# A change to a kernel

A Trainium2 kernel in raw Bass. Each change is traced through the code before it is run; then its result is given, and at the end why.

## The inputs

From the reference program:

~~~python
D_MODEL = 2048
BATCH = 1
SEQ = 256
DEPTH = 1
N_MEM = 256
NORM_EPS = 1e-6
SSD_WIDTH = D_MODEL // 2
SSD_HEAD_DIM = 64
SSD_HEADS = SSD_WIDTH // SSD_HEAD_DIM
SSD_GROUPS = 2
SSD_HEADS_PER_GROUP = SSD_HEADS // SSD_GROUPS
SSD_STATE = 128
SSD_CONV = 4
SSD_CHUNK = 128
SSD_CONV_DIM = SSD_WIDTH + 2 * SSD_GROUPS * SSD_STATE
SSD_IN = SSD_WIDTH + SSD_CONV_DIM + SSD_HEADS
RWKV_WIDTH = D_MODEL - SSD_WIDTH
RWKV_HEAD_DIM = 64
RWKV_HEADS = RWKV_WIDTH // RWKV_HEAD_DIM
RWKV_DECAY_RANK = 96
RWKV_AAA_RANK = 96
RWKV_GATE_RANK = 256
RWKV_IN = 3 * RWKV_WIDTH + RWKV_DECAY_RANK + RWKV_AAA_RANK + RWKV_GATE_RANK
RWKV_LN_EPS = 64e-5
MIX_WIDTH = SSD_WIDTH + RWKV_WIDTH
D_IN = SSD_IN + RWKV_IN
XATTN_HEADS = 4
XATTN_HEAD_DIM = D_MODEL // XATTN_HEADS
D_FF = 4 * D_MODEL
N_Q_HEADS = 16
N_KV_HEADS = 2
HEAD_DIM = 64
Q_PER_KV = N_Q_HEADS // N_KV_HEADS
WINDOW = 128
BLOCK = 128
ATTN_WIDTH = N_Q_HEADS * HEAD_DIM
KV_WIDTH = N_KV_HEADS * HEAD_DIM
SSM_GROUP = 16
def setup_inputs(seed=0):
    out = dict(first_inputs(seed))
    for name, value in second_inputs(seed + 1).items():
        if name != "x":
            out[name + "_2"] = value
    return out
def setup_inputs(seed=0):
    import zlib
    import numpy as np
    out = dict(_drawn_inputs(seed))
    spreads = {}
    factors = {'ssd_conv_b': 5.883,
     'ssd_norm_g': 4.377,
     'rwkv_w2': 6.392,
     'rwkv_a0': 3.647,
     'rwkv_k_k': 4.021,
     'rwkv_k_a': 2.707,
     'rwkv_ln_w': 7.649,
     'rwkv_ln_b': 8.0,
     'norm_x_g': 8.0,
     'norm_mem_g': 8.0,
     'norm_ffn_g': 2.973,
     'attn_norm_g_2': 6.805,
     'b_in_2': 4.392,
     'attn_sinks_2': 17.051,
     'ssm_a_re_2': 64.0,
     'ssm_a_im_2': 30.192,
     'ssm_log_dt_2': 37.48,
     'ssm_b_re_2': 41.376,
     'ssm_b_im_2': 46.216,
     'ssm_c_re_2': 42.456,
     'ssm_c_im_2': 42.584,
     'b_glu_2': 8.0,
     'ffn_norm_g_2': 3.642,
     'conv_b_2': 5.382,
     'final_norm_g_2': 7.755}
    for name, (base, spread) in spreads.items():
        noise = np.random.default_rng([zlib.crc32(name.encode()), seed]).standard_normal(out[name].shape)
        drawn = base * np.exp(spread * noise) if base else spread * noise
        out[name] = __import__('jax').numpy.asarray(drawn.astype(out[name].dtype))
    for name, factor in factors.items():
        out[name] = (out[name] * factor).astype(out[name].dtype)
    return out
~~~

## The kernel

This version passes the check below. Parts that the changes do not touch are left out, as marked.

~~~python
from contextlib import ExitStack
from dataclasses import dataclass
import numpy as np
import concourse.bass as bass
from concourse import mybir
F32 = mybir.dt.float32
F32R = mybir.dt.float32r
I32 = mybir.dt.int32
ACT = mybir.ActivationFunctionType
ALU = mybir.AluOpType
AX = mybir.AxisListType
P = 128
T = 256
D = 2048
KT = D // P
EPS = 1e-6
UNIT = 256
SCRATCH = 1024
BASE = 128 + SCRATCH
LINE = 512
ACT_AT = 160
PART_AT = ACT_AT + 64
CK = 4
RING = 4
RW = 1024 // P
# ... lines 26 to 31 left out
U_TILES = C0 + 2
RANK = 96
DT_ROW = RANK
NH = 16
Q = 128
NCH = T // Q
LEVELS = 7
# ... lines 39 to 44 stand in the diff
FT2 = FF2 // P
ST = 16
QT = ST // 4
# ... lines 48 to 56 left out
def constants():
# ... lines 58 to 62 left out
    parts = [i == j, i < j, i <= j, i > j, i >= 0 * j, (i // 64) == (j // 64), (i // 16) == (j // 16),
# ... lines 64 to 69 left out
        self.at, self.n = {}, 0
    def add(self, name, cols):
        self.at[name] = (self.n, cols)
# ... lines 73 to 138 left out
class Stream:
    def __init__(self, nc, stack, dram):
        self.nc, self.dram = nc, dram
        def sb(name, shape, dt=F32):
            return stack.enter_context(nc.sbuf_tensor(name, shape, dt))
        def sem(name):
            return stack.enter_context(nc.semaphore(name))
        self.x = sb("x", [P, KT, T])
        at = BASE + KT * T * 4
        room = sb("a0_room", [P, (ACT_AT - at) % LINE // 4])
        self.a0 = sb("a0", [P, KT, 2, T], F32R)
# ... lines 150 to 158 left out
        room = sb("stage_room", [P, (ACT_AT - at) % LINE // 4])
        self.acc = stack.enter_context(nc.psum_tensor("acc", [P, 4, 512], F32))
        self.work = stack.enter_context(nc.psum_tensor("work", [P, 4, 512], F32))
        self.s_raw = [sem(f"raw_loaded{i}") for i in range(RING)]
        self.s_hi = sem("high_split")
        self.s_lo = sem("low_split")
# ... lines 165 to 184 left out
    def par(self, name, i=None, n=1):
        at, cols = PARAMS.at[name]
        if i is None:
            return self.prm[:, at:at + cols]
        return self.prm[:, at + i:at + i + n] if isinstance(i, int) else self.prm[:, bass.ds(i + at, n)]
    def gain(self, g, i):
        if isinstance(g, str):
            return self.par(g, i)
        return g[:, i:i + 1] if isinstance(i, int) else g[:, bass.ds(i, 1)]
    def ring(self, stack, tag, parts=True):
# ... lines 195 to 202 stand in the diff
        room = sb("end_room", [P, (LINE - 128) // 4])
        self.ta = sb("ta", [P, 2, T])
        self.tb = sb("tb", [P, 2, 2, T + 4])
        if not parts:
            return
        self.th = sb("th", [P, 2, 2, T])
        self.tq = sb("tq", [P, 2, T])
    def phase(self, name, w, units, nc_, body, act, kind, **kw):
        ph = Phase(name, self.dram.get(w), units, nc_, body, act, kind, **kw)
        k = KINDS[kind]
        t = self.total
        ph.base = dict(t)
        ph.k = k
# ... lines 216 to 237 left out
    def sp(self, eng, ph, skip=0):
        def step(v, j):
            for k in range(ph.nc):
                c = (v - j) * ph.nc + (j * ph.nc + k)
                if not (isinstance(c, int) and c < skip):
                    self.load(eng, ph, c, j * ph.nc + k)
        self.loop(eng, ph, step)
    def load(self, eng, ph, c, n):
# ... lines 246 to 254 stand in the diff
            def step(v, j, ph=ph, last=last):
                first = emit if ph is phs[0] and isinstance(v, int) else None
                if ph.lead:
# ... lines 258 to 282 left out
    def act_split(self, eng, ph, v, j, emit=None, squares=None):
# ... lines 284 to 290 left out
    def act_chunk(self, eng, ph, v, j, k):
        c0 = ph.base["c"]
        n = j * ph.nc + k
        slot = (c0 + n) % RING
        eng.wait_ge(self.s_raw[slot], (v - j) * ph.nc * (16 // RING) + 16 * ((c0 + n) // RING + 1))
        at_least(eng, self.s_used, (v - j) * ph.nc + (c0 + n - RING + 1))
        eng.activation(self.hi[:, slot, :], self.raw[:, slot, :], ACT.Copy).then_inc(self.s_hi, 1)
# ... lines 298 to 307 left out
    def emit_low(self, eng, ph, pv):
        eng.wait_ge(self.s_ehigh, ph.base["emits"] * KT // 2 + pv + 1)
# ... lines 310 to 313 left out
    def act_finish(self, eng, ph, v, s):
# ... lines 315 to 337 left out
        elif kind == "z":
            eng.activation(pair(ph.out, v, ph.t0), self.tb[:, s, :, 3:3 + T], ACT.Silu).then_inc(done, 1)
# ... lines 340 to 348 left out
    def dve(self, eng, phs, aside=None, at=None, emit=None, last=None, finish=True, beside=None):
        at = at or phs[-1]
        for ph in phs:
# ... lines 352 to 376 left out
    def split_low(self, eng, ph, v, j, k):
        n = j * ph.nc + k
        slot = (ph.base["c"] + n) % RING
        eng.wait_ge(self.s_hi, (v - j) * ph.nc + (ph.base["c"] + n + 1))
        eng.tensor_tensor(self.lo[:, slot, :], self.raw[:, slot, :],
                          self.hi[:, slot, :].bitcast(F32), ALU.subtract).then_inc(self.s_lo, 1)
    def evacuate(self, eng, ph, v, s):
# ... lines 384 to 389 left out
        steps = [0]
        def link(ins):
            steps[0] += 1
            ins.then_inc(self.s_link, 1)
            eng.wait_ge(self.s_link, v * k.links + (b["links"] + steps[0]))
# ... lines 395 to 482 left out
    def gained_low(self, eng, ph, v):
        eng.wait_ge(self.s_ghigh, v + (ph.base["gain"] + 1))
# ... lines 485 to 491 left out
        for ph in phs:
# ... lines 493 to 499 left out
        if ph.kind in ("gained", "sumsq"):
# ... lines 501 to 515 left out
    def pe(self, eng, phs, beside=None):
        for ph in phs:
# ... lines 518 to 524 left out
    def unit(self, eng, ph, v, j, beside=None):
# ... lines 526 to 530 left out
        for k in range(ph.nc):
# ... lines 532 to 534 left out
            slot = (b["c"] + n) % RING
            eng.wait_ge(self.s_lo, (v - j) * ph.nc + (b["c"] + n + 1))
            if isinstance(v, int) and v == 0 and ph.after:
                if self.emitted(ph):
                    eng.wait_ge(self.s_elow, ph.after.base["emits"] * KT // 2 + 2 * (k + 1))
                elif ph.after.kind == "gained":
                    eng.wait_ge(self.s_glow, ph.after.base["gain"] + 2 * (k + 1))
                else:
                    eng.wait_ge(self.s_pool, ph.after.base["pool"] + 2 * (k + 1))
            for t in range(2):
                out = self.acc[:, s, t * T:(t + 1) * T]
                for q in range(CK):
                    kt = CK * k + q
# ... lines 548 to 563 left out
    def sum_squares(self, eng, ph):
        if self.emitted(ph):
            if ph.x_ready:
                ph.x_ready(eng)
            eng.wait_ge(self.s_esq, (ph.after.base["emits"] + 1) * KT // 2)
# ... lines 569 to 574 left out
        eng.wait_ge(self.s_pool, ph.base["pool"])
# ... lines 576 to 583 left out
def semaphores(nc, stack):
    taken = []
    def release():
        nc.clear_and_free_semaphores(taken)
        nc.all_engine_barrier()
    stack.callback(release)
    def sem(name):
        taken.append(nc.alloc_semaphore(name=name))
        return taken[-1]
    return sem
class Link:
    def __init__(self, eng, s):
        self.eng, self.s, self.n = eng, s, 0
# ... lines 597 to 604 left out
def rwkv_prepare(nc, dram, s, u, b, low, lw):
    with ExitStack() as st:
        sem = semaphores(nc, st)
# ... lines 608 to 613 left out
        xs = alloc(nc, st, "xs", [P, 32, 16])
        tmp = alloc(nc, st, "tmp16", [P, 2, 16, 16])
        f1, kk, bb, kr, vt, bt, kt, sfac, xpk, zpk = (b[n] for n in (
# ... lines 617 to 634 left out
        hat, kht, scd, evd, eva, tts = (sem(n) for n in (
            "b_and_k_ready", "k_hat_ready", "blocks_scored", "blocks_by_vector", "blocks_by_scalar", "hats_turned"))
        slot = lambda psum, i: psum[:, i // 2, (i % 2) * T:(i % 2 + 1) * T]
# ... lines 638 to 645 left out
        with nc.Block() as block:
            @block.tensor
            def _(eng):
# ... lines 649 to 679 left out
                for c, bank in enumerate((s.work, s.acc)):
# ... lines 681 to 689 left out
                    ins.then_inc(scd, 1)
# ... lines 691 to 699 left out
            def _(eng):
# ... lines 701 to 716 left out
                eng.activation(f2[:], f1[:], ACT.Exp, scale=E_HALF).then_inc(ps, 1)
                eng.wait_ge(ps, 1)
                eng.activation(f1[:], f1[:], ACT.Exp, scale=-E_HALF)
                eng.activation(sfac[:], karg[:], ACT.Exp, scale=-E_HALF).then_inc(ex, 1)
# ... lines 721 to 723 left out
                for c in range(NCH):
                    eng.wait_ge(scd, c + 1)
# ... lines 726 to 730 left out
            def _(eng):
# ... lines 732 to 779 left out
                eng.tensor_tensor(v, v, s.acc[:].rearrange("p a b -> p (a b)"), ALU.mult).then_inc(bvr, 1)
                eng.tensor_tensor(chunks(k), chunks(k), f2[:, :, 1:Q + 1], ALU.mult).then_inc(kht, 1)
                for c in range(NCH):
                    eng.wait_ge(scd, c + 1)
# ... lines 784 to 806 left out
def rwkv_chunks(nc, dram, s, u, b, low, lw):
    FIRST = 4
    NL = LEVELS - FIRST
    with ExitStack() as st:
        sem = semaphores(nc, st)
# ... lines 812 to 815 left out
        sp = b["f1"][:].rearrange("p a q -> p (a q)")[:, 0:RW * P].rearrange("p (j h n) -> p j h n", h=2, n=64)
        bb, kr, vt, bt, kt, sfac, xpk, zpk = (b[n] for n in ("bb", "kr", "vt", "bt", "kt", "sfac", "xpk", "zpk"))
# ... lines 818 to 834 left out
        with nc.Block() as block:
            @block.sync
            def _(eng):
                eng.dma_start(low[:], dram["g2"]).then_inc(lw, 16)
            @block.gpsimd
            def _(eng):
                for m in range(4):
                    for gi in range(2):
                        it = 2 * m + gi
                        at_least(eng, ur, it - 1)
                        one, mask = block_diagonal(zpk, it)
                        eng.tensor_tensor(split(zm[:, gi]), one, mask, ALU.mult).then_inc(zz, 1)
                    for q in range(FIRST, LEVELS - 1):
                        for gi in range(2):
                            it = 2 * m + gi
                            n = NL * 2 * m + 2 * (q - FIRST) + gi
                            if q == FIRST:
                                eng.wait_ge(mk, 2 * it + 1)
                            at_least(eng, pr, n - 1)
                            eng.tensor_tensor(lt[:, gi], ab[:, gi, :, 0, :], tops(f"lev{q}"), ALU.mult).then_inc(ltr, 1)
            @block.vector
            def _(eng):
                eng.memset(sp, 0.0).then_inc(sw, 1)
# ... lines 858 to 899 left out
            def _(eng):
# ... lines 901 to 928 left out
            def _(eng):
                for m in range(4):
# ... lines 931 to 997 left out
                    for gi in range(2):
# ... lines 999 to 1009 left out
                        if c == 0:
                            for j, hh, h in heads(it):
                                hd = 2 * j + hh
                                out = banks[gi][64 * hh:64 * hh + 64, 2, 64 * (h % 2):64 * (h % 2) + 64]
                                cols = slice(64 * hd, 64 * hd + 64)
# ... lines 1015 to 1024 stand in the diff
        flat = lambda t: t.rearrange("p a t -> p (a t)")
        y, bonus = u[:, R0:R0 + RW, :], u[:, V0:V0 + RW, :]
        bones = s.const("half_ones")
        ms, md, sq, vs, ro, iv, vb, gs, fin, hi, lk = (sem(n) for n in (
            "mean_sums", "centred", "centred_squared", "variance_sums",
            "deviation_ready", "deviation_inverse", "deviation_back", "gate_product", "mixed", "mixed_high",
# ... lines 1031 to 1036 stand in the diff
                    eng.matmul(s.work[:, q, :], bones, flat(y)[:, 512 * q:512 * q + 512],
                               start=True, stop=True).then_inc(ms, 1)
                for j in range(RW):
                    eng.wait_ge(sq, j // 2 + 1)
                    ins = eng.matmul(s.acc[0:16, 0, 0:T], s.const("sel")[:, 16 * j:16 * j + 16], kk[:, j, :],
                                     start=j == 0, stop=j == RW - 1)
                ins.then_inc(vs, 1)
                eng.wait_ge(lw, 48)
# ... lines 1045 to 1057 left out
            def _(eng):
                for q in range(4):
                    cols = slice(512 * q, 512 * q + 512)
                    eng.wait_ge(md, q + 1)
                    eng.activation(flat(kk[:])[:, cols], flat(yv[:])[:, cols], ACT.Square).then_inc(sq, 1)
                eng.wait_ge(vs, 1)
                eng.activation(inv[:], s.acc[0:16, 0, 0:T], ACT.Sqrt, scale=1.0 / 64,
                               bias=s.eps[0:16, 1:2]).then_inc(ro, 1)
                for h in range(2):
                    eng.wait_ge(fin, h + 1)
                    eng.activation(s.a0[:, RW + 4 * h:RW + 4 * h + 4, 0, :], yv[:, 4 * h:4 * h + 4, :],
                                   ACT.Copy).then_inc(hi, 1)
            @block.vector
            def _(eng):
# ... lines 1072 to 1093 left out
                                      s.work[:, 2 * h:2 * h + 2, :].rearrange("p a b -> p (a b)"),
                                      ALU.mult).then_inc(fin, 1)
                for h in range(2):
                    eng.wait_ge(hi, h + 1)
# ... lines 1098 to 1111 stand in the diff
        dtt, da, ax, ex, rz, z2, pl = (alloc(nc, st, n, [P, NCH, NH]) for n in (
            "dtt", "da", "ax", "ex", "rz", "z2", "pl"))
        ea = alloc(nc, st, "ea", [P, NH])
        dec = alloc(nc, st, "dec", [P, NH])
        self.s, self.wr = s, wr
        xdt = u[:, 2 * RW:3 * RW, :].rearrange("p a t -> p (a t)").rearrange("p (c n) -> p c n", c=NCH)
# ... lines 1118 to 1134 left out
        self.low = sem("ssd_low")
# ... lines 1136 to 1207 left out
        def scalar(eng):
# ... lines 1209 to 1241 left out
            for g in range(2):
                eng.wait_ge(outr, 3 + g)
                eng.activation(s.a0[:, 4 * g:4 * g + 4, 0, :], ys[:, 4 * g:4 * g + 4, :], ACT.Copy).then_inc(hir, 1)
# ... lines 1245 to 1251 left out
        def vector(eng):
# ... lines 1253 to 1258 left out
            raw = s.work[:, 0, 0:2 * P].rearrange("p (c n) -> p c n", c=NCH)[:, :, DT_ROW:DT_ROW + NH]
# ... lines 1260 to 1337 left out
            for g in range(2):
# ... lines 1339 to 1341 left out
                eng.tensor_tensor(s.a0[:, h, 1, :], ys[:, h, :], s.a0[:, h, 0, :].bitcast(F32),
                                  ALU.subtract).then_inc(self.low, 1)
        self.tensor, self.scalar, self.pool, self.vector = tensor, scalar, pool, vector
class MemoryNorm:
    def __init__(self, dram, s, vx, kx, scan, sem):
        self.dram, self.s, self.scan = dram, s, scan
# ... lines 1348 to 1354 left out
    def sp(self, eng, q):
        if q == 0:
            eng.wait_ge(self.scan.low, 2)
        n = KT * T // 4
        eng.dma_start(self.flat[:, q * n:(q + 1) * n], self.dram["mem"][:, q * n:(q + 1) * n]).then_inc(self.loaded[q], 16)
# ... lines 1360 to 1364 left out
    def act(self, eng, v):
        s = self.s
        if v in (0, 1):
            for q in (2 * v, 2 * v + 1):
                eng.wait_ge(self.loaded[q], 16)
                eng.activation(self.sq[:, 4 * q:4 * q + 4, :], self.mem[:, 4 * q:4 * q + 4, :],
                               ACT.Square).then_inc(self.squared, 1)
        if v == 4:
            eng.wait_ge(self.summed, 1)
            eng.activation(self.root, s.work[:, 0, 0:T], ACT.Sqrt, scale=1.0 / D, bias=s.eps[:, 0:1]).then_inc(self.rooted, 1)
        if v in (6, 7):
            for kt in range(KT // 2 * (v - 6), KT // 2 * (v - 5)):
                if kt % 4 == 0:
                    eng.wait_ge(self.scaled, kt // 4 + 1)
                ins = eng.activation(s.a0[:, kt, 0, :], self.mem[:, kt, :], ACT.Copy, scale=s.par("norm_mem_g", kt))
            ins.then_inc(self.high, 1)
    def dve(self, eng, v):
# ... lines 1382 to 1390 left out
        if v in (6, 7):
            eng.wait_ge(self.high, v - 5)
            for kt in range(KT // 2 * (v - 6), KT // 2 * (v - 5)):
                ins = eng.scalar_tensor_tensor(out=s.a0[:, kt, 1, :], in0=self.mem[:, kt, :],
                                               scalar=s.par("norm_mem_g", kt), in1=s.a0[:, kt, 0, :].bitcast(F32),
                                               op0=ALU.mult, op1=ALU.subtract)
            ins.then_inc(self.low, 1)
    def pool(self, eng):
        linked = Link(eng, self.link)
        eng.wait_ge(self.squared, 4)
# ... lines 1401 to 1414 stand in the diff
                h, t = i // 2, i % 2
                for d in range(4):
                    ins = eng.matmul(bank(i)[:, 0:T], qx[:, 4 * h + d, t * P:(t + 1) * P], kx[:, 4 * h + d, :],
                                     start=d == 0, stop=d == 3)
                ins.then_inc(scd, 1)
# ... lines 1420 to 1440 left out
        def _(eng):
            for i in range(8):
                eng.wait_ge(mxd, i + 1)
                eng.activation(pe_[:, i, :], bank(i)[:, 0:T], ACT.Exp, bias=mx[:, i:i + 1], scale=scale,
                               accum_out=sm[:, i:i + 1]).then_inc(exd, 1)
            for h in range(XH):
                eng.wait_ge(trd, h + 1)
                eng.activation(pt[:, h].rearrange("p m q -> p (m q)"), bank(h), ACT.Copy).then_inc(cpd, 1)
            for n in range(8):
                eng.wait_ge(pvd, n + 1)
                eng.activation(a1[:, 2 * n:2 * n + 2, 0, :], bank(4 + n % 4).rearrange("p (a t) -> p a t", a=2),
                               ACT.Copy).then_inc(hid, 1)
        @block.vector
        def _(eng):
            link = Link(eng, lk)
            for i in range(8):
                eng.wait_ge(scd, i + 1)
                link(eng.tensor_reduce(mx[:, i:i + 1], bank(i)[:, 0:T], AX.X, ALU.max))
                eng.tensor_scalar(mx[:, i:i + 1], mx[:, i:i + 1], -scale, None, ALU.mult).then_inc(mxd, 1)
            for i in range(8):
                eng.wait_ge(exd, i + 1)
                link(eng.reciprocal(sm[:, i:i + 1], sm[:, i:i + 1]))
                eng.tensor_scalar(pe_[:, i, :], pe_[:, i, :], sm[:, i:i + 1], None, ALU.mult).then_inc(nrd, 1)
            for n in range(8):
                eng.wait_ge(hid, n + 1)
                eng.tensor_tensor(a1[:, 2 * n:2 * n + 2, 1, :], bank(4 + n % 4).rearrange("p (a t) -> p a t", a=2),
                                  a1[:, 2 * n:2 * n + 2, 0, :].bitcast(F32), ALU.subtract).then_inc(lod, 1)
def stream_block(nc, s, phs):
    with nc.Block() as block:
        @block.sync
        def _(eng):
            for ph in phs:
                s.sp(eng, ph)
        @block.scalar
        def _(eng):
            s.act(eng, phs)
        @block.vector
        def _(eng):
            s.dve(eng, phs)
        @block.gpsimd
        def _(eng):
            s.pool(eng, phs)
# ... lines 1483 to 1492 stand in the diff
        a1 = alloc(nc, st, "a1", [P, KT, 2, T], F32R)
        with ExitStack() as qkv:
            qx, kx = (alloc(nc, qkv, n, [P, KT, T]) for n in ("qx", "kx"))
            vx = alloc(nc, qkv, "vx", [P, 2, D])
# ... lines 1497 to 1502 stand in the diff
                memory = MemoryNorm(dram, s, vx, kx, scan, sem)
                k = s.phase("wk", "wk", 8, 4, 2, s.a0, "plain", out=kx, ready=lambda eng: eng.wait_ge(memory.low, 2))
                v = s.phase("wv", "wv", 8, 4, 2, s.a0, "tok", out=vx)
                phs = [ws, q, k, v]
# ... lines 1507 to 1513 stand in the diff
                                memory.sp(eng, c - 4)
                        s.sp(eng, ws, skip=8)
                        for ph in phs[1:]:
                            s.sp(eng, ph)
                    @block.scalar
                    def _(eng):
                        scan.scalar(eng)
                        s.act(eng, phs, beside=(q, memory.act))
                    @block.vector
                    def _(eng):
                        scan.vector(eng)
                        s.dve(eng, phs, last=wr, beside=(q, memory.dve))
                    @block.gpsimd
                    def _(eng):
                        scan.pool(eng)
                        s.pool(eng, [ws])
                        memory.pool(eng)
                    @block.tensor
                    def _(eng):
                        for n in range(wr.units):
                            s.unit(eng, wr, n, n, beside=scan.tensor)
                        s.pe(eng, phs, beside=(q, memory.pe))
            with ExitStack() as xs:
# ... lines 1537 to 1544 stand in the diff
        sm, rt, rs, nm = (sem(g + n) for n in ("_sum", "_root", "_rstd", "_normed"))
        @block.tensor
        def _(eng):
            for t in range(2):
                ins = eng.matmul(s.work[:, 3, 0:T], s.const("ones"), s.sq[:, t, :], start=t == 0, stop=t == 1)
            ins.then_inc(sm, 1)
        @block.scalar
        def _(eng):
            eng.wait_ge(sm, 1)
            eng.activation(s.root[:], s.work[:, 3, 0:T], ACT.Sqrt, scale=1.0 / D, bias=s.eps[:, 0:1]).then_inc(rt, 1)
        @block.vector
        def _(eng):
            eng.wait_ge(rt, 1)
            eng.reciprocal(s.rstd[:], s.root[:]).then_inc(rs, 1)
            eng.wait_ge(rs, 1)
            for kt in range(KT):
                eng.scalar_tensor_tensor(out=s.x[:, kt, :], in0=s.x[:, kt, :], scalar=s.par(g, kt), in1=s.rstd[:],
                                         op0=ALU.mult, op1=ALU.mult).then_inc(nm, 1)
        if out_dram is not None:
            @block.sync
            def _(eng):
                for q in range(4):
                    eng.wait_ge(nm, 4 * q + 4)
                    eng.dma_start(out_dram[:, 1024 * q:1024 * q + 1024],
                                  s.x[:, 4 * q:4 * q + 4, :].rearrange("p a t -> p (a t)")).then_inc(rs, 16)
                eng.wait_ge(rs, 65)
# ... lines 1571 to 1586 left out
        eng.scalar_tensor_tensor(out=s.x[:, kt, :], in0=s.x[:, kt, :], scalar=s.par(g, kt), in1=self.first,
                                 op0=ALU.mult, op1=ALU.mult)
class StateTables:
    def __init__(self, nc, dram, s, stack, states, sem):
        self.dram, self.s, self.states = dram, s, states
# ... lines 1592 to 1604 left out
    def sp_inputs(self, eng):
        for n, d in (("c_re", self.cr), ("c_im", self.ci)):
            eng.dma_start(d[:], self.dram[n]).then_inc(self.loaded, 16)
    def sp_store(self, eng, half):
        eng.wait_ge(self.built, half + 1)
        for i in range(2):
            eng.dma_start(self.states[2 * half + i], self.tab[:, i, :]).then_inc(self.stored, 16)
    def stores_done(self, eng):
        eng.wait_ge(self.stored, 64)
    def act_steps(self, eng):
        eng.activation(self.dt[:], self.s.par("ldt"), ACT.Exp).then_inc(self.steps, 1)
    def act_waves(self, eng):
# ... lines 1617 to 1620 left out
    def dve_inverse(self, eng):
        eng.wait_ge(self.angles, 1)
        eng.reciprocal(self.den[:], self.den[:]).then_inc(self.inverse, 1)
    def pool_angles(self, eng):
# ... lines 1625 to 1638 left out
        eng.wait_ge(self.steps, 1)
# ... lines 1640 to 1679 left out
    def pool_tables(self, eng, half):
# ... lines 1681 to 1683 left out
        for i in range(2):
# ... lines 1685 to 1702 left out
            for k, src in enumerate((self.gr, self.gi)):
                for b in range(QT):
                    for g in range(2):
                        rows, at = slice(64 * g, 64 * g + 64), 32 * b + 16 * g
                        ins = eng.tensor_copy(placed[rows, k, b, at:at + 16], src[rows, QT * q + b, :])
                if i == 0 or k == 0:
# ... lines 1709 to 1719 stand in the diff
        self.s, self.ua, self.ah, self.pa = s, ua, ah, pa
        flat = tab[:].rearrange("p a b -> p (a b)")
        self.sc = [flat[:, 2048 * g:2048 * g + 2048] for g in range(3)]
        self.kz = keys.rearrange("p (g h) t -> p g h t", g=2)
        self.vtk = s.root[:].rearrange("p (m d) -> p m d", m=2)
        self.pt = probs.rearrange("p (a b) t -> p a (b t)", a=2)
# ... lines 1726 to 1743 left out
    def pe(self, eng, c):
# ... lines 1745 to 1766 left out
        if c == 19:
            eng.wait_ge(self.copied, 8)
            eng.wait_ge(self.low, 1)
# ... lines 1770 to 1772 left out
        if c == 22:
            eng.wait_ge(self.copied, 12)
            eng.wait_ge(self.low, 2)
            self.outputs(eng, 3)
    def turn_values(self, eng):
        s = self.s
        eng.wait_ge(s.s_evac, self.pa.base["evac"] + V2 // 2 + 1)
# ... lines 1780 to 1809 left out
    def outputs(self, eng, i):
        g = (0, 0, 1, 2)[i]
        n, hs, w = self.heads(g)
        pt = self.pt[:, g % 2]
# ... lines 1814 to 1866 left out
    def copy_probs(self, eng, g, b):
# ... lines 1868 to 1871 left out
        eng.activation(self.pt[:, g % 2, 512 * b:512 * b + 512], src, ACT.Copy).then_inc(self.copied, 1)
# ... lines 1873 to 1909 left out
    def place_keys(self, eng):
        eng.wait_ge(self.zeroed, 1)
        eng.wait_ge(self.s.s_evac, self.pa.base["evac"] + K2 // 2 + 1)
# ... lines 1913 to 1953 left out
    def output_low(self, eng, i):
        eng.wait_ge(self.high, i + 1)
        eng.tensor_tensor(self.of_output(i, 1), self.out_bank(i).rearrange("p (a q) -> p a q", a=4),
                          self.of_output(i, 0).bitcast(F32), ALU.subtract).then_inc(self.low, 1)
class StateSpace:
    LEAD = 4
    EACH = 9
    def __init__(self, dram, s, ua, pa, gates, window, states, tab, xr, xi, bq, sem):
        self.dram, self.s, self.ua, self.pa, self.gates, self.window = dram, s, ua, pa, gates, window
        self.states, self.tab, self.xrs, self.xis, self.bq = states, tab, xr, xi, bq
# ... lines 1964 to 1966 left out
        (self.lk, self.bu, self.bu_read, self.made, self.summed, self.mixed, self.gelu, self.high,
         self.low) = (sem("space_" + n) for n in (
# ... lines 1969 to 1974 left out
    def load_inputs(self, eng, q):
# ... lines 1976 to 1979 left out
        eng.dma_start(self.bq[q % 2], self.dram["b5"][q]).then_inc(self.inputs_in[q % 2], 16)
    def load_tables(self, eng, q):
# ... lines 1982 to 1985 left out
        eng.dma_start(self.tab[:, q % 2, :], self.states[q]).then_inc(self.tables_in[q % 2], 16)
    def sp(self, eng, c):
        if c == 1:
            self.load_tables(eng, 0)
            self.load_tables(eng, 1)
        if c == 10:
            self.load_inputs(eng, 2)
        if c == 20:
            self.load_inputs(eng, 3)
        if c == 21:
            self.load_tables(eng, 2)
        if c == 30:
            self.load_tables(eng, 3)
    def pe(self, eng, c):
        if c == 0:
            eng.wait_ge(self.window.copied, 12)
            eng.wait_ge(self.s.s_evac, self.pa.base["evac"] + self.pa.units)
# ... lines 2003 to 2022 left out
    def outputs(self, eng, q):
        eng.wait_ge(self.made, q + 1)
        if q < 2:
            eng.wait_ge(self.window.low, q + 3)
# ... lines 2027 to 2033 left out
    def act_last(self, eng):
# ... lines 2035 to 2038 left out
        eng.wait_ge(s.s_used, self.gates.base["c"] + self.gates.units * self.gates.nc)
        eng.wait_ge(self.gelu, 4)
        eng.activation(s.a0[:, 0:4, 0, :], ua[:, S2:S2 + 4, :], ACT.Copy).then_inc(self.high, 1)
    def dve_last(self, eng):
# ... lines 2043 to 2045 left out
        eng.tensor_tensor(s.a0[:, 0:4, 1, :], self.ua[:, S2:S2 + 4, :], s.a0[:, 0:4, 0, :].bitcast(F32),
                          ALU.subtract).then_inc(self.low, 1)
    def output(self, eng, q):
        eng.wait_ge(self.summed, q + 1)
        eng.scalar_tensor_tensor(out=self.ua[:, S2 + q, :], in0=self.ua[:, S2 + q, :], scalar=self.s.par("d2", q),
                                 in1=self.ybank(q), op0=ALU.mult, op1=ALU.add).then_inc(self.mixed, 1)
    def dve(self, eng, previous):
# ... lines 2053 to 2071 left out
        for _ in range(self.LEAD):
            one()
        for q in range(4):
# ... lines 2075 to 2078 left out
            for p in range(2):
# ... lines 2080 to 2115 left out
                        self.output(eng, q - 1)
                else:
                    ins.then_inc(self.made, 1)
# ... lines 2119 to 2125 stand in the diff
        s.ring(st, "_2")
        with ExitStack() as early:
            tables = StateTables(nc, dram, s, early, states, sem)
            s.tq2 = alloc(nc, early, "tq2", [P, 2, T])
        slp = alloc(nc, st, "slp", [P, 2 * NH])[:, 0:NH]
        small = [alloc(nc, st, n, [P, 2, NH]) for n in ("mxs", "nmx")]
        ah = alloc(nc, st, "ah", [P, KT // 2, 2, T], F32R)
        ua = alloc(nc, st, "ua", [P, GA2, T])
        with ExitStack() as early:
            tab = alloc(nc, early, "s_tab", [P, 2, S5_COLS])
# ... lines 2136 to 2142 stand in the diff
                         after=fo if q == 0 else None, sum_after=q == 0)
            if q < 3:
                down = s.phase("ffn2", "ffn2", 8, 4, 2, a1, "acc", w0=32 * q, after=up)
            else:
                down = s.phase("ffn2", "ffn2", 8, 4, 2, a1, "gained", out=s.a0, w0=32 * q, after=up, g=s.gg[:],
# ... lines 2148 to 2154 left out
        pa = s.phase("in_a", "w_in_2", GA2 // 2, 4, 2, s.a0, "bias", out=ua, g="b_in", after=ffn[-1], sum_after=True,
                     double=norm)
        w0, raw = 4 * GA2 // 2, 6
# ... lines 2158 to 2160 left out
        window = WindowAttention(s, ua, ah, pa, tab, xr[0], ub[:, KT:2 * KT, :], small, slp, sem)
        space = StateSpace(dram, s, ua, pa, ps, window, states, tab, xr, xi, bq, sem)
        ba = s.phase("br_attn", "br_attn", 4, 2, 2, ah, "br_attn", out=ub,
                     ready=lambda eng: eng.wait_ge(window.low, 4))
        g1 = s.phase("glu_g", "glu", 2, 1, 4, s.a0, "glu_gate", out=gl, g="b_glu", g0=4,
                     ready=lambda eng: eng.wait_ge(space.low, 1))
        g2 = s.phase("glu_v", "glu", 2, 1, 4, s.a0, "glu_val", out=s.a0, t0=4, src=gl, w0=2)
        bb = s.phase("br_attn", "br_attn", 4, 2, 2, ah, "br_attn", out=ub, t0=8, w0=8)
        bs = s.phase("br_ssm", "br_ssm", 8, 1, 8, s.a0[:, 4:8], "br_ssm", out=a2, src=ub, g0=KT, after=g2, lead=True)
        wo = s.phase("w_out_2", "w_out_2", 8, 4, 2, a2, "gained", out=s.a0, g="ffn2_g", after=bs)
        phs = [ba, g1, g2, bb, bs, wo]
        for q, t0 in enumerate((0, KT, 2 * KT)):
            n = min(KT, FT2 - t0)
            gate = s.phase("gate", "up_gate", n // 2, 4, 2, s.a0, "gate", out=ub, g="c2", g0=3 * t0, p0=t0,
                           taps=3, w0=2 * t0, after=wo if q == 0 else None, sum_after=q == 0)
            val = s.phase("val", "up_val", n // 2, 4, 2, s.a0, "val", out=a2, src=ub, w0=2 * t0)
# ... lines 2177 to 2189 stand in the diff
                        tables.sp_store(eng, 1)
                s.sp(eng, pa)
                tables.stores_done(eng)
                for c in range(pw.units * pw.nc):
                    s.load(eng, pw, c, c)
# ... lines 2195 to 2197 left out
                for c in range(ps.units * ps.nc):
                    s.load(eng, ps, c, c)
                    space.sp(eng, c)
                for ph in phs:
# ... lines 2202 to 2209 stand in the diff
                for v in range(ps.units):
                    s.act_split(eng, ps, v, v)
                    if 2 * v < raw:
                        eng.wait_ge(s.s_free, pw.base["u"] + 2 * v + 2)
                        for i in range(4 * v, 4 * v + 4):
                            eng.activation(ub[:, i, :], ub[:, i, :], ACT.Sigmoid, bias=s.par("b_in", GA2 + i))
                    if v:
                        s.act_finish(eng, ps, v - 1, (ps.base["u"] + v - 1) % 2)
# ... lines 2218 to 2224 stand in the diff
                    v, k = divmod(c, 4)
                    s.split_low(eng, pw, v, v, k)
                    if k == 3 and v:
                        s.evacuate(eng, pw, v - 1, (pw.base["u"] + v - 1) % 2)
                    elif k == 3:
                        s.evacuate(eng, pa, pa.units - 1, (pw.base["u"] - 1) % 2)
                    window.dve(eng, c)
                    if c < KT:
                        norm.apply(eng, "final1_g", c)
                space.dve(eng, pw)
                s.dve(eng, phs, aside=space.dve_last, at=ba, last=ps)
            @block.gpsimd
            def _(eng):
                eng.tensor_tensor(s.gg[:], s.par("final1_g"), s.par("norm2_g"), ALU.mult)
                tables.pool_angles(eng)
                s.pool(eng, ffn[0:2])
                tables.pool_factors(eng)
                tables.pool_tables(eng, 0)
                s.pool(eng, ffn[2:6])
                tables.pool_tables(eng, 1)
                s.pool(eng, ffn[6:])
                tables.stores_done(eng)
                window.pool(eng)
                s.pool(eng, phs)
            @block.tensor
            def _(eng):
                s.pe(eng, ffn + [pa])
                for v in range(pw.units):
                    s.unit(eng, pw, v, v, beside=window.pe)
                for v in range(ps.units):
                    s.unit(eng, ps, v, v, beside=space.pe)
                space.outputs(eng, 3)
                s.pe(eng, phs)
    final_norm(nc, s, "final2_g", out_dram)
def build(nc, dram, out_dram):
    with ExitStack() as whole:
        s = Stream(nc, whole, dram)
        s_load = [whole.enter_context(nc.semaphore(f"inputs_loaded{i}")) for i in range(4)]
# ... lines 2263 to 2272 stand in the diff
    eng.memset(s.eps[:, 0:1], EPS)
    eng.memset(s.eps[:, 1:2], RWKV_EPS)
    eng.memset(s.tb[:], 0.0).then_inc(s_zero, 1)
def mixers(nc, dram, s, s_load, s_prm, s_const, s_zero):
    with ExitStack() as st:
        u = alloc(nc, st, "u", [P, U_TILES, T])
        low = alloc(nc, st, "low", [P, 2, 1024])
        lw = semaphores(nc, st)("low_rank_loaded")
        with ExitStack() as rg:
            s.ring(rg, "_in")
            def loaded(eng, pv):
                if pv % 2 == 0:
                    eng.wait_ge(s_load[pv // 2], 16)
            emit = s.phase("emit", "", KT // 2, 0, 2, None, "emit", out=s.a0, g="norm_mix_g", src=loaded,
                           squares=u[:, 2 * KT:3 * KT, :])
            rw = s.phase("rwkv_in", "w_in", RWKV_TILES // 2, 4, 2, s.a0, "rwkv", out=u, after=emit,
                           sum_after=True, x_ready=lambda eng: eng.wait_ge(s_const, 16))
# ... lines 2290 to 2293 left out
            with nc.Block() as block:
                @block.sync
                def _(eng):
                    n = KT * T // 4
                    flat = s.x[:].rearrange("p a b -> p (a b)")
                    eng.dma_start(s.prm[:], dram["prm"]).then_inc(s_prm, 16)
                    for c in range(RING):
                        eng.dma_start(flat[:, c * n:(c + 1) * n], dram["x"][:, c * n:(c + 1) * n]).then_inc(s_load[c], 16)
                        s.load(eng, rw, c, c)
                    eng.dma_start(s.consts[:], dram["consts"]).then_inc(s_const, 16)
                    s.sp(eng, rw, skip=RING)
                    s.sp(eng, z)
                    s.sp(eng, conv)
                    eng.dma_start(low[:, 0, :], dram["w2"]).then_inc(lw, 16)
                    eng.dma_start(low[:, 1, :], dram["a2"]).then_inc(lw, 16)
                @block.scalar
                def _(eng):
                    eng.wait_ge(s_zero, 1)
                    eng.activation(s.eps[:, 2:3], s.eps[:, 0:1], ACT.Copy)
                    eng.wait_ge(s_prm, 16)
                    s.act(eng, phs, emit=emit)
                @block.vector
                def _(eng):
                    zero_pads(eng, s, s_zero)
                    eng.wait_ge(s_zero, 1)
                    eng.wait_ge(s_prm, 16)
                    s.dve(eng, phs, emit=emit)
# ... lines 2321 to 2328 stand in the diff
        a.reshape(rows // (CK * P), CK, P, cols // UNIT, UNIT).transpose(3, 0, 2, 1, 4)
        .reshape(-1, P, CK * UNIT))
def columns(v):
# ... lines 2332 to 2335 left out
def lay_out(i):
# ... lines 2337 to 2354 left out
    def states(a):
# ... lines 2356 to 2409 left out
def kernel(**inputs):
# ... lines 2411 to 2414 left out
    dram = {n: nc.dram_tensor("in_" + n, a.shape, F32, kind="ExternalInput").ap() for n, a in arrays.items()}
    out = nc.dram_tensor("out_dram", (P, KT * T), F32, kind="ExternalOutput").ap()
# ... lines 2417 to 2420 left out
~~~

## The check

Each version is built for the chip and then run in the instruction-level simulator with its race detector on. The run must end, and the outputs must be finite and agree with the reference within bounds. A version can fail by a data race, a semaphore race, a deadlock, NaN or inf, wrong values, a read of memory that it has not written, or a refusal by the build. The simulator fills memory that was never written with NaN and refuses most reads of bytes that still belong to an earlier tile.

## Change 1, to the kernel above

~~~diff
--- before.py
+++ after.py
@@ -39,6 +39,7 @@
 E_HALF = float(np.exp(-0.5))
 RWKV_EPS = 64e-5
 XH, XD = 4, 512
+NEXT_RING = 21504
 Q2, K2, V2, S2, GA2, GS2 = 0, 8, 9, 10, 14, 30
 U2_TILES = 46
 FF2 = 5632
@@ -195,8 +196,8 @@
         nc = self.nc
         def sb(name, shape, dt=F32):
             return stack.enter_context(nc.sbuf_tensor(name + tag, shape, dt))
+        self.raw = sb("raw", [P, RING, CK * UNIT])
         room = sb("ring_room", [P, (PART_AT - ACT_AT) // 4])
-        self.raw = sb("raw", [P, RING, CK * UNIT])
         self.hi = sb("hi", [P, RING, CK * UNIT], F32R)
         room = sb("low_room", [P, 128 // 4])
         self.lo = sb("lo", [P, RING, CK * UNIT], F32R)
@@ -246,9 +247,11 @@
         slot = (ph.base["c"] + n) % RING
         at_least(eng, self.s_lo, c + (ph.base["c"] - RING + 1))
         eng.dma_start(self.raw[:, slot, :], ph.w[c + ph.w0]).then_inc(self.s_raw[slot], 16)
-    def prefetch(self, eng, ph):
+    def prefetch(self, eng, ph, raw):
+        eng.wait_ge(self.s_lo, ph.base["c"])
         for c in range(RING):
-            self.load(eng, ph, c, c)
+            slot = (ph.base["c"] + c) % RING
+            eng.dma_start(raw[:, slot, :], ph.w[c + ph.w0]).then_inc(self.s_raw[slot], 16)
     def act(self, eng, phs, aside=None, emit=None, at=None, last=None, finish=True, beside=None):
         at = at or phs[-1]
         for ph in phs:
@@ -1015,10 +1018,12 @@
                                 eng.matmul(out, bt[:, cols], us[:, gi, column(h):column(h) + 64], start=True, stop=False)
                                 ins = eng.matmul(out, kt[:, cols], vt[:, 0, cols], start=False, stop=True)
                             ins.then_inc(sr, 1)
-def rwkv_output(nc, s, u, b, low, lw):
+def rwkv_output(nc, s, u, b, low, lw, wr):
     with ExitStack() as st:
         sem = semaphores(nc, st)
         g2 = low
+        room = alloc(nc, st, "next_room", [P, (NEXT_RING - U_TILES * T - 2 * 1024 - 16 * (Q + 1) - 2 * RW * T)])
+        raw = alloc(nc, st, "next_raw", [P, RING, CK * UNIT])
         yv = alloc(nc, st, "yv", [P, RW, T])
         inv = alloc(nc, st, "yinv", [16, T])
         kk = b["kk"]
@@ -1031,6 +1036,9 @@
             "vector_link_o"))
         slot = lambda psum, i: psum[:, i // 2, (i % 2) * T:(i % 2 + 1) * T]
         with nc.Block() as block:
+            @block.sync
+            def _(eng):
+                s.prefetch(eng, wr, raw)
             @block.tensor
             def _(eng):
                 for q in range(4):
@@ -1098,14 +1106,18 @@
                     eng.tensor_tensor(s.a0[:, RW + 4 * h:RW + 4 * h + 4, 1, :], yv[:, 4 * h:4 * h + 4, :],
                                       s.a0[:, RW + 4 * h:RW + 4 * h + 4, 0, :].bitcast(F32), ALU.subtract)
 def rwkv(nc, dram, s, u, low, lw):
+    wr = s.phase("w_out_r", "w_out_r", 8, 2, 2, s.a0[:, 8:16], "acc")
     with ExitStack() as st:
         b = {n: alloc(nc, st, n, shape) for n, shape in (
-            ("f1", [P, 2 * RW, Q + 1]), ("kk", [P, RW, T]), ("bb", [P, RW, T]),
-            ("kr", [P, RW, NCH, 2, Q]), ("vt", [P, NCH, 1024]), ("bt", [P, 1024]), ("kt", [P, 1024]),
-            ("sfac", [P, RW]), ("xpk", [P, 16 * 32]), ("zpk", [P, 16 * 32]))}
-        rwkv_prepare(nc, dram, s, u, b, low, lw)
-        rwkv_chunks(nc, dram, s, u, b, low, lw)
-        rwkv_output(nc, s, u, b, low, lw)
+            ("f1", [P, 2 * RW, Q + 1]), ("kk", [P, RW, T]), ("bb", [P, RW, T]))}
+        with ExitStack() as early:
+            b.update({n: alloc(nc, early, n, shape) for n, shape in (
+                ("kr", [P, RW, NCH, 2, Q]), ("vt", [P, NCH, 1024]), ("bt", [P, 1024]), ("kt", [P, 1024]),
+                ("sfac", [P, RW]), ("xpk", [P, 16 * 32]), ("zpk", [P, 16 * 32]))})
+            rwkv_prepare(nc, dram, s, u, b, low, lw)
+            rwkv_chunks(nc, dram, s, u, b, low, lw)
+        rwkv_output(nc, s, u, b, low, lw, wr)
+    return wr
 class ChunkedScan:
     LEAD = 4
     def __init__(self, nc, st, s, u, sem, wr):
@@ -1401,14 +1413,19 @@
         for n in (8, 4, 2):
             linked(eng.tensor_tensor(self.sq[:, 0:n, :], self.sq[:, 0:n, :], self.sq[:, n:2 * n, :], ALU.add))
         eng.tensor_tensor(self.sq[:, 0, :], self.sq[:, 0, :], self.sq[:, 1, :], ALU.add).then_inc(self.added, 1)
-def cross_attention(nc, s, qx, kx, vx, pe_, pt, stats, a1, sem):
+def cross_attention(nc, s, qx, kx, vx, pe_, pt, stats, a1, sem, fo):
     scale = XD ** -0.5
     mx, sm = stats[:, 0:8], stats[:, 8:16]
     (scd, mxd, exd, nrd, trd, cpd, pvd, hid, lod, lk) = (sem(n) for n in (
         "scores", "maxima", "exps", "probs_normed", "probs_turned", "probs_copied", "outputs",
         "outputs_high", "outputs_low", "vector_link_x"))
     bank = lambda i: (s.work if i < 4 else s.acc)[:, i % 4, :]
+    raw = qx[:].rearrange("p (r a) t -> p r (a t)", r=RING)
     with nc.Block() as block:
+        @block.sync
+        def _(eng):
+            eng.wait_ge(scd, 8)
+            s.prefetch(eng, fo, raw)
         @block.tensor
         def _(eng):
             for i in range(8):
@@ -1483,10 +1500,9 @@
         @block.tensor
         def _(eng):
             s.pe(eng, phs)
-def attentions(nc, dram, s, u):
+def attentions(nc, dram, s, u, wr):
     with ExitStack() as st:
         sem = semaphores(nc, st)
-        wr = s.phase("w_out_r", "w_out_r", 8, 2, 2, s.a0[:, 8:16], "acc")
         with ExitStack() as early:
             place = alloc(nc, early, "u_place", [P, U_TILES, T])
             scan = ChunkedScan(nc, early, s, u, sem, wr)
@@ -1497,6 +1513,7 @@
             with ExitStack() as rg:
                 room = alloc(nc, rg, "scan_room", [P, 2 * LINE])
                 s.ring(rg, "_x")
+                assert 4 * NEXT_RING == 4 * (KT * 2 * T + 3 * KT * T + 2 * LINE)
                 ws = s.phase("w_out_s", "w_out_s", 8, 2, 4, s.a0, "gained", out=a1, g="norm_x_g",
                              ready=lambda eng: eng.wait_ge(scan.low, 2))
                 q = s.phase("wq", "wq", 8, 4, 8, a1, "scaled", out=qx, after=ws, sum_after=True)
@@ -1507,7 +1524,7 @@
                 with nc.Block() as block:
                     @block.sync
                     def _(eng):
-                        s.sp(eng, wr)
+                        s.sp(eng, wr, skip=RING)
                         for c in range(8):
                             s.load(eng, ws, c, c)
                             if c >= 4:
@@ -1537,8 +1554,9 @@
                 pe_ = alloc(nc, xs, "probs", [P, 8, T])
                 pt = alloc(nc, xs, "probs_t", [P, XH, 2, T])
                 stats = alloc(nc, xs, "stats", [P, 16])
-                cross_attention(nc, s, qx, kx, vx, pe_, pt, stats, a1, semaphores(nc, xs))
-    return a1
+                fo = s.phase("wo", "wo", 8, 4, 2, a1, "gained", out=s.a0, g="norm_ffn_g")
+                cross_attention(nc, s, qx, kx, vx, pe_, pt, stats, a1, semaphores(nc, xs), fo)
+    return a1, fo
 def final_norm(nc, s, g, out_dram=None):
     with ExitStack() as st, nc.Block() as block:
         sem = semaphores(nc, st)
@@ -1709,11 +1727,6 @@
                     link(ins)
         ins.then_inc(self.built, 1)
         eng.wait_ge(self.built, half + 1)
-def clear_pads(nc, s):
-    with nc.Block() as block:
-        @block.vector
-        def _(eng):
-            eng.memset(s.tb[:], 0.0)
 class WindowAttention:
     BANKS = 4
     def __init__(self, s, ua, ah, pa, tab, keys, probs, small, slp, sem):
@@ -2119,7 +2132,7 @@
                     eng.wait_ge(self.made, q + 1)
         while done[0] < chunks:
             one()
-def feed_forwards(nc, dram, s, a1, out_dram, states):
+def feed_forwards(nc, dram, s, a1, fo, out_dram, states):
     with ExitStack() as st:
         sem = semaphores(nc, st)
         ub = alloc(nc, st, "ub", [P, 2 * KT, T])
@@ -2136,7 +2149,6 @@
             reals = alloc(nc, early, "s_xr", [P, 2, QT, T])
             small += [alloc(nc, early, n, [P, 2, NH]) for n in ("smw", "skw")]
         a2 = alloc(nc, st, "a2", [P, KT, 2, T], F32R)
-        fo = s.phase("wo", "wo", 8, 4, 2, a1, "gained", out=s.a0, g="norm_ffn_g")
         ffn = [fo]
         for q in range(4):
             up = s.phase("ffn1", "ffn1", 8, 4, 2, s.a0, "relu2", out=a1, w0=32 * q,
@@ -2177,13 +2189,20 @@
             down = s.phase("down", "down", 8, n // 4, 4 if n % 16 else 2, a2, "sumsq" if q == 2 else "acc",
                            w0=32 * q, after=val)
             phs += [gate, val, down]
-        clear_pads(nc, s)
+        cleared = sem("pads_cleared")
+        def steps(eng, v):
+            if v == 0:
+                tables.act_steps(eng)
+        def clear_pads(eng, v):
+            if v == 0:
+                eng.memset(s.tb[:], 0.0).then_inc(cleared, 1)
+                eng.wait_ge(cleared, 1)
         with nc.Block() as block:
             @block.sync
             def _(eng):
                 tables.sp_inputs(eng)
                 for ph in ffn:
-                    s.sp(eng, ph)
+                    s.sp(eng, ph, skip=RING if ph is fo else 0)
                     if ph is ffn[3]:
                         tables.sp_store(eng, 0)
                     if ph is ffn[7]:
@@ -2202,8 +2221,7 @@
                     s.sp(eng, ph)
             @block.scalar
             def _(eng):
-                tables.act_steps(eng)
-                s.act(eng, ffn + [pa], aside=tables.act_waves, at=ffn[1], finish=False)
+                s.act(eng, ffn + [pa], aside=tables.act_waves, at=ffn[1], finish=False, beside=(fo, steps))
                 for c in range(pw.units * pw.nc):
                     s.act_chunk(eng, pw, c // 4, c // 4, c % 4)
                     window.act(eng, c)
@@ -2218,7 +2236,7 @@
                 s.act(eng, phs, aside=space.act_last, at=ba, last=ps)
             @block.vector
             def _(eng):
-                s.dve(eng, ffn, aside=tables.dve_inverse, at=ffn[1], finish=False)
+                s.dve(eng, ffn, aside=tables.dve_inverse, at=ffn[1], finish=False, beside=(fo, clear_pads))
                 tables.stores_done(eng)
                 s.dve(eng, [pa], last=ffn[-1], finish=False)
                 for c in range(pw.units * pw.nc):
@@ -2263,10 +2281,10 @@
         s_const = whole.enter_context(nc.semaphore("constants_loaded"))
         s_prm = whole.enter_context(nc.semaphore("parameters_loaded"))
         s_zero = whole.enter_context(nc.semaphore("pads_zeroed"))
-        u = mixers(nc, dram, s, s_load, s_prm, s_const, s_zero)
+        u, wr = mixers(nc, dram, s, s_load, s_prm, s_const, s_zero)
         states = nc.dram_tensor("state_tables", (4, P, S5_COLS), F32, kind="Internal").ap()
-        a1 = attentions(nc, dram, s, u)
-        feed_forwards(nc, dram, s, a1, out_dram, states)
+        a1, fo = attentions(nc, dram, s, u, wr)
+        feed_forwards(nc, dram, s, a1, fo, out_dram, states)
 def alloc(nc, stack, name, shape, dt=F32):
     return stack.enter_context(nc.sbuf_tensor(name, shape, dt))
 def zero_pads(eng, s, s_zero):
@@ -2321,8 +2339,8 @@
                 @block.tensor
                 def _(eng):
                     s.pe(eng, phs)
-        rwkv(nc, dram, s, u, low, lw)
-    return u
+        wr = rwkv(nc, dram, s, u, low, lw)
+    return u, wr
 def tiled(a):
     rows, cols = a.shape
     return np.ascontiguousarray(
~~~

### Trace

1. Hunks in order.
- `NEXT_RING = 21504` is a new float offset.
- `ring`: `raw` is allocated before the 16-float `ring_room`. `hi` and everything after keep their places; `raw` moves 64 bytes down.
- `prefetch` takes a buffer, waits on `s_lo`, and issues RING DMAs on `s_raw[slot]`.
- `rwkv_output` gains `next_room`, `next_raw` and a sync queue.
- `rwkv` creates `wr` and frees `kr`..`zpk` before the output step.
- `cross_attention` prefetches `fo` into a view of `qx` after `scd` reaches 8.
- `attentions` receives `wr`, skips RING of its chunks, creates `fo`, and asserts the offset.
- The `clear_pads` block goes; memset and `act_steps` become `beside` hooks on `fo`.
- `fo` skips RING loads; returns are rewired.

2. Does `next_raw` sit where `raw_x` will sit? In floats from the base of `u`: `u` is U_TILES*256, `low` 2048, `f1` 16*129 = 2064, `kk` and `bb` 2048 each. The room subtracts exactly these from 21504, so `next_raw` starts at 21504 provided the room is positive. C0 is left out, but `squares=u[:, 2 * KT:3 * KT, :]` needs 48 tiles. With 48 the sum is 12288 + 2048 + 2064 + 4096 = 20496, and the room is 1008. In `attentions`, the `early` stack has closed before `a1`, so `a1` is 0..8192, `qx`, `kx`, `vx` run to 20480, and `scan_room` of 1024 brings 21504. `raw` is now first in the ring, so it starts there. The assertion is in the same units and holds: 8192 + 12288 + 1024 = 21504.

3. Does the early DMA hit live data in `rwkv_output`? `next_raw` covers 21504..25600. With 48 tiles, `kr` was 20496..24592 and `vt` 24592..26640, so it overwrites both. Their last printed uses are in `rwkv_chunks`, such as `eng.matmul(out, kt[:, cols], vt[:, 0, cols], ...)`. That block has ended, and `release` puts an `all_engine_barrier` after it. The printed part of `rwkv_output` uses `kk`, `u`, `low`, `yv` and `inv`; `yv` now starts at 25600 and `inv` at 27648, above the raw slots. Some lines of its PE and vector queues are left out and cannot be tested. No printed line reads a freed name.

4. Does anything write 21504..25600 between the prefetch and its reader? The scan's tensors lie after `u_place`, and the scan runs in the same block as the ring. In the old text `raw_x` started at 21520 and was already loaded while the scan ran. Only the 64 bytes 21504..21520 are new ground. The scan's full allocation is left out; the printed ones (`dtt`.. and `ea`, `dec`) add 256 floats above 12288, far below. No overlap is shown.

5. Counts for `wr`. `wr` was the first phase made in `attentions`; it is now made at the start of `rwkv`, with no other printed phase between, so `base` keeps its value B. Prefetch waits `s_lo >= B`: all earlier chunks split. `load` for chunk 3 would have waited 3 + B - 3 = B, the same number, so the wait is reachable. Slots (B+0..3)%4 each get +16 once. `act_chunk` waits `16 * ((c0 + n) // RING + 1)`, the same count as with the old loads. Chunk 4 reuses slot B%4 after `s_lo >= B+1`, that is after chunk 0 was read by both ACT and the split. Chunk 15, the last, waits B + 12. One semaphore per slot keeps at most one DMA counted per semaphore, as the Trainium skill's DMA page asks for in-flight transfers.

6. Does `skip=RING` really skip? `sp` skips only for integer `c`. `wr` has nc = 2, body 2: chunks 0..3 are units 0 and 1, one whole body. `fo` has nc = 4: chunks 0..3 are unit 0. The precedents are `rw` with body 2 and skip 4 in one unit, and `ws` with body 4, nc 2 and skip 8, one whole body. Both fit a first body with integer `v`. `loop` itself is left out, so this rests on those cases. If the first trip were not integer, four chunks would be loaded twice; no printed line shows that.

7. `fo` into `qx`. The view `"p (r a) t -> p r (a t)"` with r = 4 gives 4 slots of 4 x 256 = 1024 floats each, the shape of `raw`. `qx` is 8192..12288. In `feed_forwards`, `ub` takes 2*16*256 = 8192 and `s.ring(st, "_2")` follows directly, so `raw_2` is at 8192. This is why `raw` had to precede its room.

8. Is `qx` dead when the DMA starts? Its printed readers are the score matmuls; the last of each `i` does `then_inc(scd, 1)`. For i = 0 the count is 1, for i = 3 it is 4, for i = 7 it is 8. By the Trainium skill's tensor-engine page, matmuls complete in program order, so 8 means all 32 have read. Sync's `eng.wait_ge(scd, 8)` closes the write-after-read. Probabilities, `a1` and `vx` lie elsewhere. `scd` is cleared only after the block, by the stack's callback, so sync's wait is past.

9. `fo` counts. It is created after `ws, q, k, v` and was formerly the first phase of `feed_forwards`; the order is kept. `s_lo >= base["c"]` is already met when the earlier stream block has finished. Chunks 4..31 then use ordinary `load`. `s_raw` is not among the cleared semaphores, so transfers still in flight over the barrier are counted correctly.

10. The memset of `tb`. At `v == 0` the vector queue runs `eng.memset(s.tb[:], 0.0).then_inc(cleared, 1)` and then waits 1, so nothing later on that queue overtakes it. `tb` is the `_2` tensor, since `ring` was called earlier. A consumer on ACT in later phases is reached through `s_free` from vector instructions issued after that wait. Evacuation of unit 0 follows unit 0's matmuls, hence its splits. Whether the hook comes before or after `split_low` of unit 0 is in left-out lines; `split_low` does not touch `tb`. The earlier block with its barrier is lost, but the release of `attentions` still ends in one.

11. Could `v == 0` misfire in the looped trips, where `v` may be a register value? A true result would repeat the memset or the Exp. The memset would only matter if `fo`, of kind "gained", kept data in `tb`; those lines are left out. `v` 0 as an integer is supported by `ph is phs[0] and isinstance(v, int)`, since `fo` is `phs[0]` of that call.

12. Does moving `act_steps` cause a cycle? GpSimd runs `pool_angles`, which waits `self.steps` 1, before `s.pool(eng, ffn[0:2])`. ACT reaches the hook in unit 0 of `fo`, needing only the prefetched raw chunks and slot reuse through PE. `fo` has no `after` and no `ready`, so PE's unit 0 waits on `s_lo` and, for units of earlier phases, on `s_free`. ACT does not need GpSimd before the hook, so steps rises and GpSimd continues. `act_waves` still comes later, at `ffn[1]`.

13. Forecast. Both prefetched buffers land on the address their later reader uses, the counts are unchanged, and no cycle appears. The riskiest new access is the `fo` DMA over `qx`, closed by `eng.wait_ge(scd, 8)`. The remaining doubts are the left-out `loop`, the hook's behaviour on a register `v`, and unseen lines of `rwkv_output`. A pass is expected.

Verdict before the run: it passes the check (chance of passing: 80 in 100).

### Result

The version read memory that it had not written, or went out of bounds.

~~~text
RuntimeError: Attempt to read data for sbuf tensor raw_x (id: 86) accessed memory that's potentially conflicting with
  - next_raw (line 2289, 
~~~

## Trying a fix

The simulator refuses a read through `raw_x` because its bytes still belong to `next_raw`. Line 2289 is the allocation inside `alloc`; the list is cut after it. In `rwkv_output`, `s.prefetch(eng, wr, raw)` writes through `next_raw`. Then `s.ring(rg, "_x")` creates another tensor at float 21504, and `skip=RING` removes the four loads that would have written it before `act_chunk` and `split_low` read `self.raw`. Equal addresses, all that step 2 proves, do not make one tensor. `fo` repeats the slip: written through `qx`, read through `raw_2`. The ring must read and refill through the tensor that was prefetched, while its own allocation reserves the bytes. `u` under `u_place` and the returned `a1` already work so. Restoring the loads would undo the change.

~~~diff
--- before.py
+++ after.py
@@ -249,4 +249,5 @@
         eng.dma_start(self.raw[:, slot, :], ph.w[c + ph.w0]).then_inc(self.s_raw[slot], 16)
     def prefetch(self, eng, ph, raw):
+        self.ahead = raw
         eng.wait_ge(self.s_lo, ph.base["c"])
         for c in range(RING):
@@ -1514,4 +1515,5 @@
                 room = alloc(nc, rg, "scan_room", [P, 2 * LINE])
                 s.ring(rg, "_x")
+                s.raw = s.ahead
                 assert 4 * NEXT_RING == 4 * (KT * 2 * T + 3 * KT * T + 2 * LINE)
                 ws = s.phase("w_out_s", "w_out_s", 8, 2, 4, s.a0, "gained", out=a1, g="norm_x_g",
@@ -2138,4 +2140,5 @@
         ub = alloc(nc, st, "ub", [P, 2 * KT, T])
         s.ring(st, "_2")
+        s.raw = s.ahead
         with ExitStack() as early:
             tables = StateTables(nc, dram, s, early, states, sem)
~~~

Prefetch, later loads, ACT and the split now name one tensor in each ring: `next_raw`, then the view of `qx`. Addresses, space and semaphore counts stay as they were, and handles kept past their stack have precedents in `u` and `a1`. The risk lies in left-out lines that may need `s.raw` to be a tensor rather than a view, and in a fault that this one hid, such as the hooks at `v == 0`. A pass is likely. Chance of passing: 77 in 100.

The patched version passed the check.

The pass confirms that the check accepts both rings with one tensor each; it was not run on a chip. Only the naming changes: addresses, transfers and waits stay, so the check is quieted while the program does the same as before. No overlap is given up. No run tested the `_2` line alone. "The ring must read and refill" overstates: later loads could fill `raw_x` if the four prefetched chunks were read through `next_raw` (not run).

## Why change 1 failed

The check's text gives the rule: most reads of bytes that still belong to an earlier tile are refused. Before change 1, `load` wrote each chunk through the same `self.raw` that its readers used. A chip would likely see no harm (not run): both names cover the same bytes, and `act_chunk` waits for the full 16 per load, which the Trainium skill's DMA page says means that all data has landed.

The trace in hindsight. Step 2 asked only "does `next_raw` sit where `raw_x` will sit?" and closed on equal offsets. No step asked who writes `raw_x` before its first read. Step 7 repeated the assumption for `raw_2` over `qx`, and step 13 rested the pass on it.

The kernel already showed the form that the patched version uses: the scan works on `u` through the handle passed in, after the stack that allocated it has closed, while `place = alloc(nc, early, "u_place", ...)` keeps the scan's own tensors off those bytes as they are allocated.

Step 2's total of 20496 used 48 tiles, which `squares=u[:, 2 * KT:3 * KT, :]` gives only as a minimum. The offset 21504 does not depend on it, since the room subtracts `U_TILES * T`. The recounts in steps 5 and 8 hold: chunk 4 waits for `s_lo` B + 1, and `scd` ends at 8.

To carry over. When a write through one tensor fills bytes that a later allocation covers, check that they are read through the tensor that was written; in this simulator most reads at an equal address under a new name, with no write under that name first, are refused as another tile's data.
